# Hybrid transformer layer: windowed attention, chunked RWKV-style recurrence, gated feed-forward

A Trainium2 kernel in raw Bass, and a series of changes to it. Each change is traced through the code, then its result is given.

The kernel runs five engine streams in one `nc.Block()`, ordered against each other only by counted semaphores. SP loads weight tiles into `raw`, ACT and the GPSIMD engine split them into `whi` and `wlo`, and PE forms each dense product from three matmuls per 128-row step, mostly in two `dense` PSUM banks. Six further PSUM banks, `R[0]` to `R[5]`, serve the attention stage and then the recurrence, which handles `PAIRS` = 8 pairs of heads: block products, a five-level triangular inverse in `Y`, and a loop over 8 chunks. `Fill` places pieces of the dense work between these steps on PE, ACT and DVE. The two branches are then merged, and a gated feed-forward in `GROUPS_F` = 4 groups follows, with a last sum of squares over `facc`.

## The inputs

The reference program's inputs, by name, type and shape:

~~~text
x: float32 [1, 512, 2048]
norm_mix: float32 [1, 2048]
norm_ffn: float32 [1, 2048]
norm_final: float32 [2048]
w_in: float32 [1, 2048, 8992]
attn_sinks: float32 [1, 16]
tshift_mix: float32 [1, 3360]
decay_up: float32 [1, 64, 1024]
decay_bias: float32 [1, 1024]
iclr_up: float32 [1, 64, 1024]
iclr_bias: float32 [1, 1024]
gate_up: float32 [1, 160, 1024]
k_k: float32 [1, 1024]
k_a: float32 [1, 1024]
r_k: float32 [1, 16, 64]
lnx_w: float32 [1, 1024]
lnx_b: float32 [1, 1024]
vres_down: float32 [0, 2048, 32]
vres_mix: float32 [0, 32]
vres_up: float32 [0, 32, 1024]
vres_bias: float32 [0, 1024]
w_branch_attn: float32 [1, 1024, 2048]
w_branch_rwkv: float32 [1, 1024, 2048]
w_out: float32 [1, 2048, 2048]
ffn_gate: float32 [1, 2048, 5632]
ffn_up: float32 [1, 2048, 5632]
ffn_down: float32 [1, 5632, 2048]
~~~

## The kernel

This version passes the check below. Parts that the changes do not touch are left out, as marked.

~~~python
import math
from contextlib import ExitStack
import numpy as np
import concourse.bass as bass
from concourse import mybir
P = 128
D_MODEL, T_SEQ = 2048, 512
KD = D_MODEL // P
HEADS, HD = 16, 64
KV_HEADS = 4
GROUP = HEADS // KV_HEADS
WIDTH = HEADS * HD
KV_WIDTH = KV_HEADS * HD
PAIRS = WIDTH // P
BLOCK = 128
NB = T_SEQ // BLOCK
CHUNK = 64
CHUNKS = T_SEQ // CHUNK
LEVELS = 5
HALF = P // 2
LAMBDA = math.exp(-0.5)
DECAY_RANK, ICLR_RANK, GATE_RANK = 64, 64, 160
FFN_HIDDEN = -(-8 * D_MODEL // (3 * 256)) * 256
GROUPS_F = 4
FG = FFN_HIDDEN // P // GROUPS_F
NORM_EPS, LNX_EPS = 1e-5, 64e-5
SLOT = KD * P
DSLOT = FG * P
STAGES = KV_HEADS // 2
ATT_TILES = 2 + GROUP
LOW0 = STAGES * ATT_TILES
N_LOW = 3
RW0 = LOW0 + N_LOW
RW_TILES = 7
# ... lines 35 to 37 left out
FGRP = 2 * FG + KD
C_MUK, C_MUR, C_MUV, C_DB, C_IB, C_KK, C_KA, C_RK, C_LW, C_LB = range(10)
NCST = 10
UNITS = 2 * NB
ATT_FILL = ({"scores": 6, "probs": 4, "out": 2, "first": 0}, {"first": 8, "scores": 2, "probs": 1, "out": 2})
# ... lines 43 to 45 left out
FILL = {"prep": 2, "tok": 2, "solve": 2, "level_a": 2, "level_b": 1, "rhs": 2, "u": 2, "state": 1,
# ... lines 47 to 49 left out
def index(i, per, off):
    return i * per + off, off % 2, i * (per // 2) + off // 2
def ffn_index(g, i, off):
    off += FFN0
    return g * FGRP + i * 2 + off, off % 2, g * (FGRP // 2) + i + off // 2
class Arena:
    def __init__(self, nc, at):
        self.nc, self.at = nc, at
    def __call__(self, name, shape, dt=mybir.dt.float32):
        size = int(np.prod(shape)) * (1 if dt == mybir.dt.uint8 else 4)
        t = self.nc.alloc_sbuf_tensor_at(name, [P] + list(shape), dt, offset=self.at)
        self.at += -(-size // 32) * 32
        return t
def build_layer(nc, xT, w_slots, w_ups, w_gu, w_down, norms, pair_cst, low_mu,
                sinks, consts, scan_lq, level_masks, att_cst, out):
    f32, f32r, u8 = mybir.dt.float32, mybir.dt.float32r, mybir.dt.uint8
    ALU, ACT = mybir.AluOpType, mybir.ActivationFunctionType
    AX = mybir.AxisListType.X
    MUL, ADD, SUB = ALU.mult, ALU.add, ALU.subtract
    V, A, PE = nc.vector, nc.scalar, nc.tensor
    gates_dram = nc.dram_tensor("gates_dram", (4 * PAIRS, P, T_SEQ), f32, kind="Internal").ap()
    y_dram = nc.dram_tensor("y_dram", (2 * PAIRS, P, T_SEQ), f32, kind="Internal").ap()
    x2_dram = nc.dram_tensor("x2_dram", (KD, P, T_SEQ), f32, kind="Internal").ap()
# ... lines 73 to 89 left out
    X = start("X", [KD, T_SEQ])
# ... lines 91 to 124 left out
    Y = rw("Y", [2, NB, P])
# ... lines 126 to 130 left out
    S, SA = rw("S", [P]), rw("SA", [P])
# ... lines 132 to 148 left out
    merged_end = keep.at + 2 * KD * T_SEQ * 4
    fend = Arena(nc, merged_end + T_SEQ * 4)
    G_lo = fend("G_lo", [FG, T_SEQ], f32r)
    facc, fsq = fend("facc", [T_SEQ]), fend("fsq", [T_SEQ])
    assert ffn.at <= merged_end
    assert max(rw.at, att.at, early.at, late.at, fend.at) <= nc.sbuf_usable_end
    with ExitStack() as ctx:
        def sem(name):
            return ctx.enter_context(nc.semaphore(name))
        dense = [ctx.enter_context(nc.psum_tensor(f"dense{i}", [P, T_SEQ], f32)) for i in range(2)]
        R = [ctx.enter_context(nc.psum_tensor(f"work{i}", [P, T_SEQ], f32)) for i in range(6)]
        RA, RB = (R[3], R[5]), (R[4], R[0])
        RL = (R[2], R[0])
        raw_loaded = [sem(f"raw_loaded{s}") for s in range(2)]
        hi_ready, lo_ready = sem("hi_ready"), sem("lo_ready")
        tile_done = sem("tile_done")
        evacuated = sem("evacuated")
        cst_loaded, att_loaded, rw_loaded = sem("cst_loaded"), sem("att_loaded"), sem("rw_loaded")
        norms_loaded = sem("norms_loaded")
        x_loaded = [sem(f"x_loaded{g}") for g in range(KD // 2)]
        sq_ready, ss_done = sem("sq_ready"), sem("ss_done")
        sq_used = [sem("sq_used_even"), sem("sq_used_odd")]
        ms_ready, rms_ready = sem("ms_ready"), sem("rms_ready")
        h_hi_ready, h_lo_ready = sem("h_hi_ready"), sem("h_lo_ready")
        low_ready, shifted = sem("low_ready"), sem("shifted")
        zeroed = sem("zeroed")
        vt_done, vtok_ready = sem("vt_done"), sem("vtok_ready")
        scores_done, stats_ready, exp_done = sem("scores_done"), sem("stats_ready"), sem("exp_done")
        probs_ready, pt_done, pt_read = sem("probs_ready"), sem("pt_done"), sem("pt_read")
        pv_done, pv_read = sem("pv_done"), sem("pv_read")
        yatt_stored = sem("yatt_stored")
        ups_loaded = [sem(f"ups_loaded{s}") for s in range(2)]
        cp_ready, ups_done, up_read = sem("cp_ready"), sem("ups_done"), sem("up_read")
        cum_ready, exps_ready = sem("cum_ready"), sem("exps_ready")
        ksq_ready, kn_done, kn_read, kn_root = (
            sem("ksq_ready"), sem("kn_done"), sem("kn_read"), sem("kn_root"))
        prep_ready, bonus_done, bonus_read = sem("prep_ready"), sem("bonus_done"), sem("bonus_read")
        tok_done, tok_read, g_done, g_read = (
            sem("tok_done"), sem("tok_read"), sem("g_done"), sem("g_read"))
        l_read = sem("l_read")
        ln_done, ln_read, lv_done, lv_read = (
            sem("ln_done"), sem("ln_read"), sem("lv_done"), sem("lv_read"))
        x_done, x_read, w1_done, w1_read = (
            sem("x_done"), sem("x_read"), sem("w1_done"), sem("w1_read"))
        p2_done, p2_seen, p2_read = sem("p2_done"), sem("p2_seen"), sem("p2_read")
        m1_done, rhs_ready, m2_done, u_ready = (
            sem("m1_done"), sem("rhs_ready"), sem("m2_done"), sem("u_ready"))
        m3_done, s_ready, sa_ready = sem("m3_done"), sem("s_ready"), sem("sa_ready")
        y_done, y_ready = sem("y_done"), sem("y_ready")
        cen_done, cen_read = sem("cen_done"), sem("cen_read")
        var_done, var_read, var_root = sem("var_done"), sem("var_read"), sem("var_root")
        y_fin, y_stored = sem("y_fin"), sem("y_stored")
# ... lines 201 to 207 left out
        bank_read = sem("bank_read")
        x2_ready, x2sq_ready, x2_hi, x2_lo, acc_ready = (
            sem("x2_ready"), sem("x2sq_ready"), sem("x2_hi"), sem("x2_lo"), sem("acc_ready"))
        x2_stored = [sem(f"x2_stored{s}") for s in range(2)]
        ss2_done, ms2_ready, rms2_ready, rstd_ready = (
            sem("ss2_done"), sem("ms2_ready"), sem("rms2_ready"), sem("rstd_ready"))
        resid_loaded = sem("resid_loaded")
        gate_n_ready, silu_ready, hid_ready, g_hi_ready, g_lo_ready = (
            sem("gate_n_ready"), sem("silu_ready"), sem("hid_ready"), sem("g_hi_ready"),
            sem("g_lo_ready"))
        fin_ready, fsq_ready, out_ready, out_stored = (
            sem("fin_ready"), sem("fsq_ready"), sem("out_ready"), sem("out_stored"))
        def g_bank(w):
            return ((R[3], R[4]), (R[5], R[0]))[w % 2][w // 2 % 2]
        def by_block(ap):
            return ap.rearrange("p (t n) -> p t n", t=NB)
        def R_half(bank):
            return bank[:, 0:NB * HALF].rearrange("p (t n) -> p t n", t=NB)
        def second_halves(ap, level):
            dims = "p t" if len(ap.shape) == 3 else "p"
            split = ap.rearrange(f"{dims} (g two n) -> {dims} g two n", two=2, n=2 << level)
            return split[:, :, :, 1, :] if len(ap.shape) == 3 else split[:, :, 1, :]
        def wide(ap, n):
            return ap.unsqueeze(1).to_broadcast([P, n, ap.shape[-1]])
        def tile_of(buf, m):
            return buf[:, m, :] if isinstance(m, int) else buf[:, bass.ds(m, 1), :].rearrange(
                "p a n -> p (a n)")
        class Fill:
            def __init__(self, step, counts=FILL):
                self.pos, self.step, self.counts = 0, step, counts
            def __call__(self, place):
                for _ in range(self.counts[place]):
                    self.step(self.pos // KD, self.pos % KD)
                    self.pos += 1
        block = ctx.enter_context(nc.Block())
        @block.sync
        def _(sp):
            def load(ix, src=None, cols=SLOT):
                n, s, _ = ix
                src = w_slots[n] if src is None else src
                if not (isinstance(n, int) and n < 2):
                    sp.wait_ge(lo_ready, n - 1)
                sp.dma_start(raw[s][:, 0:cols], src).then_inc(raw_loaded[s], 16)
# ... lines 251 to 268 left out
            sp.dma_start(cp_all[:], pair_cst).then_inc(rw_loaded, 16)
            def load_pair(i, u, store=True):
                p = i * 2 + u
                sp.wait_ge(ups_done, p + 1)
                sp.dma_start(ups[u % 2][:], w_ups[p]).then_inc(ups_loaded[u % 2], 16)
                for j in range(RW_TILES):
                    load(index(i, 2 * RW_TILES, RW0 + 2 + u * RW_TILES + j))
                    if j == 0 and store:
                        sp.wait_ge(y_fin, p)
                        sp.dma_start(y_dram[p + PAIRS - 1], bonus[:]).then_inc(y_stored, 16)
# ... lines 279 to 316 left out
            def load_down(g):
                with sp.Fori(0, KD // 2) as i:
                    for u in range(2):
                        load(ffn_index(g, i, 2 * FG + u), w_down[g * KD + i * 2 + u], DSLOT)
# ... lines 321 to 344 left out
            def low_part(ix, cols=SLOT):
                n, s, _ = ix
                pool.wait_ge(hi_ready, n + 1)
                nc.gpsimd.tensor_tensor(wlo[s][:, 0:cols], raw[s][:, 0:cols],
                                        whi[s][:, 0:cols].bitcast(f32), SUB).then_inc(lo_ready, 1)
# ... lines 350 to 379 left out
        def _(act):
# ... lines 381 to 385 left out
            for s in range(2):
                act.sem_inc(gate_stored[s], 16)
                act.sem_inc(x2_stored[s], 16)
            def copy(dst, src, scale=1.0):
                return A.activation(dst, src, ACT.Copy, scale=scale)
            def split(ix, cols=SLOT):
                n, s, h = ix
                act.wait_ge(raw_loaded[s], h * 16 + 16)
                if not (isinstance(n, int) and n < 2):
                    act.wait_ge(tile_done, n - 1)
                copy(whi[s][:, 0:cols], raw[s][:, 0:cols]).then_inc(hi_ready, 1)
            act.wait_ge(norms_loaded, 16)
            def hi_part(k):
                act.wait_ge(x_loaded[k // 2], 16)
                copy(H_hi[:, k, :], X[:, k, :], norm_g[:, 0, k:k + 1]).then_inc(h_hi_ready, 1)
            def square(k):
                if k >= 4:
                    act.wait_ge(sq_used[k % 2], k // 2 - 1)
                A.activation(sq[k % 4][:], X[:, k, :], ACT.Square).then_inc(sq_ready, 1)
# ... lines 405 to 413 left out
            act.wait_ge(tile_done, 1)
            copy(kT[0][:, BLOCK:BLOCK + T_SEQ], dense[0][:]).then_inc(evacuated, 1)
            split(index(0, 2, 2))
            act.wait_ge(tile_done, 2)
            copy(vT[0][:], dense[1][:]).then_inc(evacuated, 1)
            act.wait_ge(ms_ready, 1)
            A.activation(rstd1[:], rstd1[:], ACT.Sqrt).then_inc(rms_ready, 1)
            for n in range(1, ATT_TILES):
                split(index(0, 2, n + 2))
            for g in range(STAGES):
                def next_tile(tile, k):
                    if k == KD - 1:
                        split(index(0, 2, FILL_TILE0[g] + tile + 2))
                fill = Fill(next_tile, ATT_FILL[g])
                def exps(w):
                    act.wait_ge(stats_ready, g * UNITS + w + 1)
                    for h in range(GROUP):
                        A.activation(probs[w % 2][:, h, :], probs[w % 2][:, h, :], ACT.Exp,
                                     bias=negmax[w % 2][:, h:h + 1],
                                     accum_out=rowsum[w % 2][:, h:h + 1])
                    A.activation(sinkexp[w % 2][:], sinkexp[w % 2][:], ACT.Exp).then_inc(exp_done, 1)
                act.wait_ge(vt_done, g + 1)
                act.wait_ge(zeroed, 2)
                copy(vtok[g][:, 1:NB + 1, :], by_block(R[0][:])).then_inc(vtok_ready, 1)
                exps(0)
                fill("first")
                for w in range(UNITS):
                    e, b = w // NB, w % NB
                    W = g * UNITS + w
# ... lines 443 to 445 left out
                    copy(pT[:, 0, :], R[5][:])
                    copy(pT[:, 1, :], R[0][:]).then_inc(pt_read, 1)
                    if w + 1 < UNITS:
                        exps(w + 1)
# ... lines 450 to 463 left out
            with act.Fori(0, PAIRS // 2) as i:
                for u in range(2):
                    p = i * 2 + u
                    c = cp[u]
                    def front_tile(j):
                        split(index(i, 2 * RW_TILES, RW0 + u * RW_TILES + j + 2))
# ... lines 470 to 486 left out
                    A.activation(icl[:], R[1][:], ACT.Sigmoid, bias=c[:, C_IB:C_IB + 1]
                                 ).then_inc(up_read, 1)
                    copy(gbuf[:], R[2][:]).then_inc(up_read, 1)
                    act.wait_ge(cum_ready, p + 1)
                    A.activation(a_in[:], csum[:], ACT.Exp, scale=-LAMBDA)
                    A.activation(zq[:, :, 0, :], zq[:, :, 0, :], ACT.Exp, scale=-LAMBDA)
                    A.activation(grow[:], csum[:], ACT.Exp, scale=LAMBDA).then_inc(exps_ready, 1)
                    front_tile(1)
                    act.wait_ge(kn_read, p + 1)
                    A.activation(tmp1[:], tmp1[:], ACT.Sqrt).then_inc(kn_root, 1)
                    front_tile(2)
                    fill("prep")
                    for bank, dst, count in ((R[1], btok, 1), (R[2], ktok, 2), (R[0], vtk, 3)):
                        act.wait_ge(tok_done, p * 3 + count)
                        copy(dst[:], by_block(bank[:])).then_inc(tok_read, 1)
                    fill("tok")
                    for w in range(2 * NB):
                        act.wait_ge(g_read, p * (2 * NB) + w + 1)
                        copy(Xi[:, w % 2, w // 2, :], g_bank(w)[:, 0:P]).then_inc(l_read, 1)
                    fill("solve")
                    for e in range(2):
                        act.wait_ge(ln_done, p * 2 + e + 1)
                        copy(Ln[:, e], by_block(RL[e][:])).then_inc(ln_read, 1)
                    act.wait_ge(lv_done, p + 1)
                    copy(lv[:], by_block(R[1][:])).then_inc(lv_read, 1)
                    for level in range(LEVELS):
                        for e in range(2):
                            act.wait_ge(x_done, p * (2 * LEVELS) + 2 * level + e + 1)
                            copy(Xi[:, e], by_block(RA[e][:])).then_inc(x_read, 1)
                            act.wait_ge(w1_done, p * (2 * LEVELS) + 2 * level + e + 1)
                            copy(W1[:, e], R_half(RB[e])).then_inc(w1_read, 1)
                        fill("level_a")
                        fill("level_b")
                    for n in range(CHUNKS):
                        t, lo = n // 2, CHUNK * (n % 2)
                        if n + 1 < CHUNKS:
                            end = n * CHUNK + CHUNK - 1
                            act.wait_ge(s_ready, p * CHUNKS + n + 1)
                            copy(SA[:], S[:], a_in[:, end:end + 1]).then_inc(sa_ready, 1)
                        act.wait_ge(m2_done, p * CHUNKS + n + 1)
                        copy(utok[lo:lo + CHUNK, t, :], R[3][lo:lo + CHUNK, 0:P]).then_inc(u_ready, 1)
                        if n:
                            fill("u")
# ... lines 530 to 533 left out
                    act.wait_ge(y_done, p + 1)
                    copy(csum[:], R[5][:]).then_inc(y_ready, 1)
                    fill("y")
                    act.wait_ge(cen_done, p + 1)
# ... lines 538 to 543 left out
            for k in range(KD - 1):
                act.wait_ge(ystage_loaded[k // 2], 16)
                copy(H_hi[:, k, :], ystage[:, k, :]).then_inc(yb_hi, 1)
            act.wait_ge(y_fin, PAIRS)
            copy(H_hi[:, KD - 1, :], bonus[:]).then_inc(yb_hi, 1)
            with act.Fori(0, KD // 2) as i:
                for u in range(2):
                    m = i * 2 + u
                    split(index(i, 2, MERGE0 + u + 2))
                    act.wait_ge(mrg_ready, m + 1)
                    copy(tile_of(M_hi, m), mrg[u][:]).then_inc(m_hi_ready, 1)
            with act.Fori(0, KD // 2) as i:
                for u in range(2):
# ... lines 557 to 559 left out
                    act.dma_start(x2_dram[m], x2[u][:]).then_inc(x2_stored[u], 16)
                    act.wait_ge(acc_ready, m + 1)
                    A.activation(sqx[:], x2[u][:], ACT.Square).then_inc(x2sq_ready, 1)
                    copy(tile_of(H_hi, m), x2[u][:], norm_g[:, 1, bass.ds(m, 1)]).then_inc(x2_hi, 1)
            act.wait_ge(ms2_ready, 1)
            A.activation(rstd[:], rstd[:], ACT.Sqrt).then_inc(rms2_ready, 1)
            def hidden(g, t, cols):
                for u in range(2):
                    if u == 1:
                        hn = g * FG + t
                        act.wait_ge(gate_n_ready, hn + 1)
                        A.activation(gate_s[:], gate_n[:], ACT.Silu).then_inc(silu_ready, 1)
                    split(ffn_index(g, t, u + 2), cols)
                    if u == 1:
                        act.wait_ge(hid_ready, hn + 1)
                        copy(tile_of(G_hi, t), hid[:]).then_inc(g_hi_ready, 1)
            def last_square(m):
                act.wait_ge(fin_ready, m + 1)
                act.wait_ge(acc_ready, m + KD + 1)
                A.activation(fsq[:], tile_of(resid, m), ACT.Square).then_inc(fsq_ready, 1)
            def hidden_tiles(g):
                with act.Fori(0, FG - 1) as t:
                    hidden(g, t, SLOT)
                hidden(g, FG - 1, DSLOT)
# ... lines 584 to 600 left out
        def _(dve):
# ... lines 602 to 604 left out
            def fence():
                V.drain()
# ... lines 607 to 635 left out
            def evacuate(dst, n, s):
                dve.wait_ge(tile_done, n + 1)
                V.tensor_tensor(dst, rstd1[:], dense[s][:], MUL).then_inc(evacuated, 1)
            def evacuate_qkv(g, j):
                n = g * ATT_TILES + j
                if j == 0:
                    evacuate(kT[g][:, BLOCK:BLOCK + T_SEQ], n, n % 2)
                elif j == 1:
                    evacuate(vT[g][:], n, n % 2)
                else:
                    dve.wait_ge(tile_done, n + 1)
                    V.scalar_tensor_tensor(qT[g][:, j - 2, :], dense[n % 2][:], HD ** -0.5, rstd1[:],
                                           MUL, MUL).then_inc(evacuated, 1)
            def shift(dst, mu, scratch=tmp1):
                fence()
                cur, prev = proj[:, 1:T_SEQ + 1], proj[:, 0:T_SEQ]
                V.tensor_tensor(scratch[:], prev, cur, SUB)
                fence()
                V.scalar_tensor_tensor(dst, scratch[:], mu, cur, MUL, ADD).then_inc(shifted, 1)
# ... lines 655 to 657 left out
            for g in range(STAGES):
                def next_tile(tile, k):
                    if k < KD - 1:
                        return
                    if g + 1 < STAGES:
                        evacuate_qkv(g + 1, tile)
                    else:
                        evacuate(proj[:, 1:T_SEQ + 1], LOW0 + tile, tile % 2)
                        shift(low[tile][:], lowmu[:, tile:tile + 1])
                fill = Fill(next_tile, ATT_FILL[g])
                def stats(w):
                    e, b = w // NB, w % NB
                    W = g * UNITS + w
# ... lines 671 to 712 left out
            with dve.Fori(0, PAIRS // 2) as i:
                for u in range(2):
# ... lines 715 to 719 left out
                    def gate_step(tile, k):
                        if k < KD - 1:
                            return
                        dve.wait_ge(gate_stored[tile % 2], (p * 2 + tile // 2) * 16 + 16)
                        evacuate(gout[tile % 2][:], n0 + 3 + tile, (s0 + 3 + tile) % 2)
# ... lines 725 to 736 left out
                    fence()
                    V.tensor_tensor(zn, by_block(csum[:]), by_block(grow[:]), SUB).then_inc(cum_ready, 1)
                    V.tensor_scalar(tmp2[:], icl[:], 1.0, col(C_KA), SUB, MUL)
                    fence()
# ... lines 741 to 755 left out
                    fence()
                    V.tensor_tensor(zn, zn, by_block(kkbuf[:]), MUL)
                    V.scalar_tensor_tensor(tmp1[:], icl[:], -1.0, kkbuf[:], MUL, MUL)
                    fence()
                    V.tensor_tensor(icl[:], tmp1[:], grow[:], MUL).then_inc(prep_ready, 1)
                    evacuate(proj[:, 1:T_SEQ + 1], n0 + 2, s0)
                    shift(vbuf[:], col(C_MUV))
                    V.tensor_copy(Y[:].rearrange("p e t n -> p (e t) n"), wide(ident, 2 * NB))
                    fence()
                    dve.wait_ge(bonus_done, p + 1)
                    dve.wait_ge(y_stored, p * 16 + 16)
                    V.tensor_tensor(bonus[:], vbuf[:], R[3][:], MUL).then_inc(bonus_read, 1)
                    fill("prep")
                    fill("tok")
                    for t in range(NB):
                        for e in range(2):
                            bank = g_bank(2 * t + e)
                            dve.wait_ge(g_done, p * (2 * NB) + 2 * t + e + 1)
                            V.tensor_tensor(lq[:, e, t].rearrange("p a b -> p (a b)"),
                                            bank[:, P:4 * P], lq_mask, MUL)
                            V.copy_predicated(Y[:, e, t, :], masks[:, 0:P], bank[:, 0:P]
                                              ).then_inc(g_read, 1)
                    fill("solve")
                    for level in range(LEVELS):
                        fill("level_a")
                        for e in range(2):
                            dve.wait_ge(p2_done, p * (2 * LEVELS) + 2 * level + e + 1)
                            dve.sem_inc(p2_seen, 1)
                            mask = masks[:, P + level * HALF:P + (level + 1) * HALF]
                            V.copy_predicated(
                                second_halves(Y[:, e], level),
                                wide(mask, NB).rearrange("p t (g n) -> p t g n", n=2 << level),
                                R_half(RA[e]).rearrange("p t (g n) -> p t g n", n=2 << level)
                            ).then_inc(p2_read, 1)
                        fill("level_b")
                    V.memset(S[:], 0.0).then_inc(s_ready, 1)
                    for n in range(CHUNKS):
                        t, lo = n // 2, CHUNK * (n % 2)
                        dve.wait_ge(m1_done, p * CHUNKS + n + 1)
                        if n == 0:
                            dve.wait_ge(lv_read, p + 1)
                        V.tensor_tensor(rhs[lo:lo + CHUNK, t, :], lv[lo:lo + CHUNK, t, :],
                                        R[2][lo:lo + CHUNK, 0:P], ADD).then_inc(rhs_ready, 1)
                        if n:
                            fill("u")
# ... lines 801 to 844 left out
            with dve.Fori(0, KD // 2) as i:
                for u in range(2):
# ... lines 847 to 850 left out
                    dve.wait_ge(tile_done, m + OUT0 + 1)
                    V.tensor_tensor(x2[u][:], xin[u][:], bank[:], ADD).then_inc(bank_read, 1)
                    V.drain().then_inc(x2_ready, 1)
                    dve.wait_ge(x2sq_ready, m + 1)
                    V.tensor_tensor(sqacc[:], sqacc[:], sqx[:], ADD).then_inc(acc_ready, 1)
                    dve.wait_ge(x2_hi, m + 1)
                    V.scalar_tensor_tensor(tile_of(H_lo, m), x2[u][:], norm_g[:, 1, bass.ds(m, 1)],
                                           tile_of(H_hi, m).bitcast(f32), MUL, SUB
                                           ).then_inc(x2_lo, 1)
            dve.wait_ge(ss2_done, 1)
            V.tensor_scalar(rstd[:], R[2][:], 1.0 / D_MODEL, NORM_EPS, MUL, ADD).then_inc(ms2_ready, 1)
            dve.wait_ge(rms2_ready, 1)
# ... lines 863 to 879 left out
            def down_tile(g, i, u):
                n, s, _ = ffn_index(g, i, 2 * FG + u)
                m = i * 2 + u
                dve.wait_ge(tile_done, n + 1)
                V.tensor_tensor(tile_of(resid, m), tile_of(resid, m), dense[s][:], ADD
                                ).then_inc(bank_read, 1)
# ... lines 886 to 894 left out
            with dve.Fori(0, KD // 2) as i:
                for u in range(2):
                    m = i * 2 + u
                    down_tile(GROUPS_F - 1, i, u)
                    V.drain().then_inc(fin_ready, 1)
                    dve.wait_ge(fsq_ready, m + 1)
                    V.tensor_tensor(facc[:], facc[:], fsq[:], ADD).then_inc(acc_ready, 1)
            dve.wait_ge(ss2_done, 2)
            V.tensor_scalar(rstd[:], R[2][:], 1.0 / D_MODEL, NORM_EPS, MUL, ADD).then_inc(ms2_ready, 1)
            dve.wait_ge(rms2_ready, 2)
# ... lines 905 to 910 left out
        def _(pe):
            pe.sem_inc(pt_done, 2)
            pe.sem_inc(pv_done, 1)
            pe.sem_inc(ups_done, 2)
            def steps(s, bank, ks, first, last, hi=H_hi, lo=H_lo, w0=0):
                for k in ks:
                    wk = slice((k - w0) * P, (k - w0 + 1) * P)
                    PE.matmul(bank[:], whi[s][:, wk], hi[:, k, :], start=(k == first), stop=False)
                    PE.matmul(bank[:], whi[s][:, wk], lo[:, k, :], start=False, stop=False)
                    done = PE.matmul(bank[:], wlo[s][:, wk], hi[:, k, :], start=False, stop=(k == last))
                return done
            def front_tile(ix):
                n, s, _ = ix
                pe.wait_ge(lo_ready, n + 1)
                pe.wait_ge(evacuated, n + 1)
                steps(s, dense[s], range(KD), 0, KD - 1).then_inc(tile_done, 1)
# ... lines 927 to 946 left out
            for g in range(STAGES):
                def next_tile(tile, k):
                    n, s, _ = index(0, 2, FILL_TILE0[g] + tile)
                    if k == 0:
                        pe.wait_ge(lo_ready, n + 1)
                        pe.wait_ge(evacuated, n + 1)
                    done = steps(s, dense[s], [k], 0, KD - 1)
                    if k == KD - 1:
                        done.then_inc(tile_done, 1)
                fill = Fill(next_tile, ATT_FILL[g])
                def scores(w):
                    e, b = w // NB, w % NB
                    pe.wait_ge(pv_read, g * UNITS + w + 1)
                    rows = slice(e * HD, e * HD + HD)
                    for h in range(GROUP):
                        done = PE.matmul(
                            R[1 + 2 * (w % 2) + h // 2][:, (h % 2) * 2 * BLOCK:(h % 2 + 1) * 2 * BLOCK],
                            qT[g][rows, h, b * BLOCK:(b + 1) * BLOCK],
                            kT[g][rows, b * BLOCK:(b + 2) * BLOCK], start=True, stop=True)
                    done.then_inc(scores_done, 1)
# ... lines 967 to 973 left out
                for w in range(UNITS):
                    e, b = w // NB, w % NB
                    W = g * UNITS + w
# ... lines 977 to 997 left out
            with pe.Fori(0, PAIRS // 2) as i:
                for u in range(2):
                    p = i * 2 + u
                    heads = [slice(e * HD, e * HD + HD) for e in range(2)]
                    def tile_ix(j):
                        return index(i, 2 * RW_TILES, RW0 + u * RW_TILES + j)
                    def gate_step(tile, k):
                        n, s, _ = tile_ix(3 + tile)
                        if k == 0:
                            pe.wait_ge(lo_ready, n + 1)
                            pe.wait_ge(evacuated, n + 1)
                        done = steps(s, dense[s], [k], 0, KD - 1)
                        if k == KD - 1:
                            done.then_inc(tile_done, 1)
# ... lines 1012 to 1026 left out
                    pe.wait_ge(ksq_ready, p + 1)
                    PE.matmul(R[3][:], head_ones, tmp1[:], start=True, stop=True).then_inc(kn_done, 1)
                    front_tile(tile_ix(2))
                    fill("prep")
                    pe.wait_ge(prep_ready, p + 1)
                    PE.matmul(R[3][:], head_ones, tmp2[:], start=True, stop=True).then_inc(bonus_done, 1)
                    for bank, src in ((R[1], icl), (R[2], kap), (R[0], vbuf)):
                        if src is vbuf:
                            pe.wait_ge(shifted, p * 3 + N_LOW + 3)
                        for t in range(NB):
                            done = PE.transpose(bank[:, t * P:(t + 1) * P], src[:, t * P:(t + 1) * P],
                                                ident)
                        done.then_inc(tok_done, 1)
                    fill("tok")
                    pe.wait_ge(bonus_read, p + 1)
                    pe.wait_ge(tok_read, p * 3 + 3)
                    for t in range(NB):
                        for e in range(2):
                            w = 2 * t + e
                            bank = g_bank(w)
                            if w >= 4:
                                pe.wait_ge(l_read, p * (2 * NB) + w - 3)
                            tok = slice(t * P, (t + 1) * P)
                            both = zq[heads[e], t].rearrange("p a n -> p (a n)")
                            PE.matmul(bank[:, 0:2 * P], icl[heads[e], tok], both, start=True, stop=True)
                            PE.matmul(bank[:, 2 * P:4 * P], kap[heads[e], tok], both,
                                      start=True, stop=True).then_inc(g_done, 1)
                    fill("solve")
                    pe.wait_ge(g_read, (p + 1) * (2 * NB))
                    for t in range(NB):
                        for e in range(2):
                            done = PE.matmul(R[1][:, t * P + e * HD:t * P + e * HD + HD],
                                             lq[:, e, t, 1, :], vtk[:, t, heads[e]],
                                             start=True, stop=True)
                    done.then_inc(lv_done, 1)
                    pe.wait_ge(l_read, (p + 1) * (2 * NB))
                    for e in range(2):
                        for t in range(NB):
                            done = PE.transpose(RL[e][:, t * P:(t + 1) * P], Xi[:, e, t, :], ident)
                        done.then_inc(ln_done, 1)
                    for level in range(LEVELS):
                        done_l = p * (2 * LEVELS) + 2 * level
                        for e in range(2):
                            if level:
                                pe.wait_ge(p2_read, done_l - 2 + e + 1)
                            for t in range(NB):
                                done = PE.transpose(RA[e][:, t * P:(t + 1) * P], Y[:, e, t, :], ident)
                            done.then_inc(x_done, 1)
                            if not level:
                                pe.wait_ge(ln_read, p * 2 + e + 1)
                            for t in range(NB):
                                if level < LEVELS - 1:
                                    done = PE.matmul(RB[e][:, t * HALF:(t + 1) * HALF], Ln[:, e, t, :],
                                                     second_halves(Y[:, e, t, :], level),
                                                     start=True, stop=True)
                                    continue
                                for lo in (0, CHUNK):
                                    mid, c0 = lo + CHUNK // 2, t * HALF + lo // 2
                                    done = PE.matmul(RB[e][lo:mid, c0:c0 + CHUNK // 2],
                                                     Ln[:, e, t, lo:mid],
                                                     Y[:, e, t, mid:lo + CHUNK], start=True, stop=True)
                            done.then_inc(w1_done, 1)
                        fill("level_a")
                        for e in range(2):
                            pe.wait_ge(x_read, done_l + e + 1)
                            pe.wait_ge(w1_read, done_l + e + 1)
                            for t in range(NB):
                                if level < LEVELS - 1:
                                    done = PE.matmul(RA[e][:, t * HALF:(t + 1) * HALF], Xi[:, e, t, :],
                                                     W1[:, e, t, :], start=True, stop=True)
                                    continue
                                for lo in (0, CHUNK):
                                    mid, c0 = lo + CHUNK // 2, t * HALF + lo // 2
                                    done = PE.matmul(RA[e][lo:mid, c0:c0 + CHUNK // 2],
                                                     Xi[:, e, t, lo:mid],
                                                     W1[:, e, t, lo // 2:mid - lo // 2],
                                                     start=True, stop=True)
                            done.then_inc(p2_done, 1)
                        fill("level_b")
                    pe.wait_ge(p2_read, (p + 1) * (2 * LEVELS))
                    for n in range(CHUNKS):
                        t, lo = n // 2, CHUNK * (n % 2)
                        here = slice(lo, lo + CHUNK)
                        pe.wait_ge(s_ready, p * CHUNKS + n + 1)
                        PE.matmul(R[2][here, 0:P], zq[:, t, 0, here], S[:], start=True, stop=True
                                  ).then_inc(m1_done, 1)
                        PE.matmul(R[5][:, t * P + lo:t * P + lo + CHUNK], S[:], zq[:, t, 1, here],
                                  start=(n % 2 == 0), stop=False, skip_group_check=True)
                        fill("rhs")
                        pe.wait_ge(rhs_ready, p * CHUNKS + n + 1)
                        for e in range(2):
                            done = PE.matmul(R[3][here, heads[e]], Y[:, e, t, here],
                                             rhs[:, t, heads[e]], start=True, stop=True)
                        done.then_inc(m2_done, 1)
                        fill("u")
                        pe.wait_ge(u_ready, p * CHUNKS + n + 1)
                        if n + 1 < CHUNKS:
                            PE.matmul(R[4][:, 0:P], btok[here, t, :], utok[here, t, :],
                                      start=True, stop=False)
                            PE.matmul(R[4][:, 0:P], ktok[here, t, :], vtk[here, t, :],
                                      start=False, stop=True).then_inc(m3_done, 1)
                        if n % 2:
                            for e in range(2):
# ... lines 1130 to 1138 left out
                    pe.wait_ge(y_ready, p + 1)
                    PE.matmul(R[0][:], head_center, csum[:], start=True, stop=True).then_inc(cen_done, 1)
                    fill("center")
                    pe.wait_ge(cen_read, p + 2)
                    PE.matmul(R[1][:], head_mean, tmp1[:], start=True, stop=True).then_inc(var_done, 1)
            pe.wait_ge(evacuated, MERGE0 + 2)
            pe.wait_ge(cen_read, PAIRS + 1)
# ... lines 1146 to 1149 left out
            def merge_steps(u, half, ks):
                lo_done, flag = ((attn_lo, attn_half), (rwkv_lo, tile_done))[half]
                for k in ks:
                    pe.wait_ge(lo_done, k + 1)
                    done = steps((MERGE0 + u) % 2, halves[u][half], [half * PAIRS + k],
                                 half * PAIRS, half * PAIRS + PAIRS - 1)
                    if k == PAIRS - 1:
                        done.then_inc(flag, 1)
# ... lines 1158 to 1162 left out
            with pe.Fori(1, KD // 2) as i:
                for u in range(2):
# ... lines 1165 to 1167 left out
                    for half, flag in ((0, attn_half), (1, tile_done)):
                        ks = range(half * PAIRS, (half + 1) * PAIRS)
                        steps(s, halves[u][half], ks, ks[0], ks[-1]).then_inc(flag, 1)
            def later_tile(ix, ks=KD, hi=H_hi, lo=H_lo):
                n, s, _ = ix
                pe.wait_ge(lo_ready, n + 1)
                pe.wait_ge(bank_read, n - OUT0 + 1)
                steps(s, dense[s], range(ks), 0, ks - 1, hi, lo).then_inc(tile_done, 1)
            def tile_as_ready(ix, ready, count, depth=KD, hi=H_hi, lo=H_lo):
                n, s, _ = ix
                pe.wait_ge(lo_ready, n + 1)
                pe.wait_ge(bank_read, n - OUT0 + 1)
                pe.wait_ge(ready, count - 1)
                steps(s, dense[s], range(depth - 1), 0, depth - 1, hi, lo)
                pe.wait_ge(ready, count)
                steps(s, dense[s], [depth - 1], 0, depth - 1, hi, lo).then_inc(tile_done, 1)
            tile_as_ready(index(0, 2, OUT0), m_lo_ready, KD, KD, M_hi, M_lo)
            later_tile(index(0, 2, OUT0 + 1), KD, M_hi, M_lo)
# ... lines 1186 to 1188 left out
            def down_tiles(g):
                tile_as_ready(ffn_index(g, 0, 2 * FG), g_lo_ready, g * FG + FG, FG, G_hi, G_lo)
                later_tile(ffn_index(g, 0, 2 * FG + 1), FG, G_hi, G_lo)
                with pe.Fori(1, KD // 2) as i:
                    for u in range(2):
                        later_tile(ffn_index(g, i, 2 * FG + u), FG, G_hi, G_lo)
            tile_as_ready(ffn_index(0, 0, 0), x2_lo, KD)
            PE.matmul(R[2][:], ones, sqacc[:], start=True, stop=True).then_inc(ss2_done, 1)
            later_tile(ffn_index(0, 0, 1))
            with pe.Fori(1, FG) as t:
                for u in range(2):
                    later_tile(ffn_index(0, t, u))
            down_tiles(0)
            with pe.Fori(1, GROUPS_F) as g:
                with pe.Fori(0, FG) as t:
                    for u in range(2):
                        later_tile(ffn_index(g, t, u))
                down_tiles(g)
            pe.wait_ge(acc_ready, 2 * KD + 1)
            PE.matmul(R[2][:], ones, facc[:], start=True, stop=True).then_inc(ss2_done, 1)
def _tiles(w):
    k, n = w.shape
    return np.ascontiguousarray(w.reshape(k // P, P, n // P, P).transpose(2, 1, 0, 3)).reshape(n // P, P, k)
def _shape_constants():
    i = np.arange(P)
    eye = np.eye(P, dtype=np.float32)
    head = (i[:, None] // HD == i[None, :] // HD).astype(np.float32)
    consts = np.stack([eye, np.ones((P, P), np.float32), head, head / HD, eye - head / HD], 1)
    s, t = i[:, None], i[None, :]
    same = s // CHUNK == t // CHUNK
    lq_mask = np.stack([same & (t >= s), same & (t > s), same & (t >= s)], 1).astype(np.float32)
    scan = np.broadcast_to((np.arange(T_SEQ) % CHUNK != 0).astype(np.float32), (P, T_SEQ))
    scan_lq = np.concatenate([scan, lq_mask.reshape(P, 3 * P)], 1)
    levels = []
    for l in range(LEVELS + 1):
        cols = t[:, (i >> l) % 2 == 1] if l else t
        levels.append((s // (2 << l) == cols // (2 << l)) & ((s >> l) % 2 == 0)
# ... lines 1226 to 1235 left out
def kernel(**inputs):
# ... lines 1237 to 1285 left out
    args = {n: nc.dram_tensor(n, v.shape, mybir.dt.from_np(v.dtype), kind="ExternalInput").ap()
            for n, v in arrays.items()}
    out = nc.dram_tensor("out", (KD, P, T_SEQ), mybir.dt.float32, kind="ExternalOutput").ap()
# ... lines 1289 to 1292 left out
~~~

## The check

Each version is built for the chip and then run in the instruction-level simulator with its race detector on. The run must end, and the outputs must be finite and agree with the reference within bounds. A version can fail by a data race (a PSUM bank conflict among them), a semaphore race, a deadlock, NaN or inf, wrong values, a read of memory that it has not written, or a refusal by the build. The simulator fills memory that was never written with NaN and refuses most reads of bytes that still belong to an earlier tile.

## Change 1, to the kernel above

~~~diff
--- before.py
+++ after.py
@@ -1051,8 +1051,15 @@
                             PE.matmul(bank[:, 0:2 * P], icl[heads[e], tok], both, start=True, stop=True)
                             PE.matmul(bank[:, 2 * P:4 * P], kap[heads[e], tok], both,
                                       start=True, stop=True).then_inc(g_done, 1)
+                    for e in range(2):
+                        for t in range(NB):
+                            tok = slice(t * P, (t + 1) * P)
+                            done = PE.matmul(R[1 + e][:, tok], zq[heads[e], t, 0, :], icl[heads[e], tok],
+                                             start=True, stop=True)
+                        done.then_inc(ln_done, 1)
                     fill("solve")
                     pe.wait_ge(g_read, (p + 1) * (2 * NB))
+                    pe.wait_ge(ln_read, p * 2 + 2)
                     for t in range(NB):
                         for e in range(2):
                             done = PE.matmul(R[1][:, t * P + e * HD:t * P + e * HD + HD],
~~~

PE now also multiplies `zq` by `icl` into `R[1 + e]`, raising `ln_done`, and waits on `ln_read` before the `lv` matmuls; the transposes into `RL` stay. Two things are to be checked: whether each `ln_done` count ACT waits for means that `RL[e]` holds the block meant for `Ln`, and whether the new `ln_read` wait can be met before PE's later instructions run.

ACT waits for `ln_done` at `p * 2 + e + 1` and then reads `RL[e]`: `R[2]` for `e` = 0, `R[0]` for `e` = 1. PE now raises `ln_done` twice in the new loop and twice more after the `RL` transposes, four per pair against waits that advance by two. In pair 0, count 1 comes from the `e` = 0 products, which lie in `R[1]`. PE goes on without a wait to `e` = 1, whose four matmuls write `R[1 + e]` = `R[2]`. Count 1 places ACT behind the `e` = 0 matmuls only, so its copy of `R[2]` is unordered with those writes.

A second fault follows: count 2 sends ACT to `R[0]`, which holds the `w` = 7 products, and the real transposes raise 3 and 4, which pair 1 takes for its own. That gives wrong values, but the collision comes with the first copy.

The new wait for `ln_read` at `p * 2 + 2` can be met. ACT's copies need counts that PE has raised before reaching it, and PE's `fill("solve")` stands ahead of it too.

Verdict: it fails with a data race.

Result: the version failed with a data race.

~~~text
PsumBankConflict: PSUM bank conflict (core 0): Activation READ(work2) and the earlier PE WRITE(work2) both use PSUM bank 4, partitions 0-31, and nothing orders them: the earlier instruction is PE instruction #1152 and engine Activation is only synchronized with PE instructions through #1148. Two engines may not access one 2048-byte PSUM bank within the same 32-partition quadrant at the same time, reads included and whether or not their bytes overlap (here partitions 0-127 on PE and 0-127 on Activation): the bank is one single-ported RAM per partition and the hardware does not arbitrate. On trn2 the NEFF runs to completion and NRT reports TRAINIUM_NC_ERROR_TYPE_PSUM_COLLISION (NRT_EXEC_COMPLETED_WITH_ERR, code 1004), a colliding read can return corrupted data and a colliding Activation or DVE write is mostly dropped; measured for every pairing of a PE write, an Activation read or write and a DVE read or write in one block, clean across quadrants and across banks. Order the two with a semaphore wait, or put them on different banks. (neuron-cc's scheduler fences such pairs, in a pass concourse does not run; Tile serializes the accesses to each PSUM bank.)
[cut]
~~~

## Change 2, to the kernel above

~~~diff
--- before.py
+++ after.py
@@ -158,7 +158,6 @@
         dense = [ctx.enter_context(nc.psum_tensor(f"dense{i}", [P, T_SEQ], f32)) for i in range(2)]
         R = [ctx.enter_context(nc.psum_tensor(f"work{i}", [P, T_SEQ], f32)) for i in range(6)]
         RA, RB = (R[3], R[5]), (R[4], R[0])
-        RL = (R[2], R[0])
         raw_loaded = [sem(f"raw_loaded{s}") for s in range(2)]
         hi_ready, lo_ready = sem("hi_ready"), sem("lo_ready")
         tile_done = sem("tile_done")
@@ -185,7 +184,6 @@
         prep_ready, bonus_done, bonus_read = sem("prep_ready"), sem("bonus_done"), sem("bonus_read")
         tok_done, tok_read, g_done, g_read = (
             sem("tok_done"), sem("tok_read"), sem("g_done"), sem("g_read"))
-        l_read = sem("l_read")
         ln_done, ln_read, lv_done, lv_read = (
             sem("ln_done"), sem("ln_read"), sem("lv_done"), sem("lv_read"))
         x_done, x_read, w1_done, w1_read = (
@@ -217,8 +215,6 @@
             sem("g_lo_ready"))
         fin_ready, fsq_ready, out_ready, out_stored = (
             sem("fin_ready"), sem("fsq_ready"), sem("out_ready"), sem("out_stored"))
-        def g_bank(w):
-            return ((R[3], R[4]), (R[5], R[0]))[w % 2][w // 2 % 2]
         def by_block(ap):
             return ap.rearrange("p (t n) -> p t n", t=NB)
         def R_half(bank):
@@ -500,13 +496,10 @@
                         act.wait_ge(tok_done, p * 3 + count)
                         copy(dst[:], by_block(bank[:])).then_inc(tok_read, 1)
                     fill("tok")
-                    for w in range(2 * NB):
-                        act.wait_ge(g_read, p * (2 * NB) + w + 1)
-                        copy(Xi[:, w % 2, w // 2, :], g_bank(w)[:, 0:P]).then_inc(l_read, 1)
-                    fill("solve")
                     for e in range(2):
                         act.wait_ge(ln_done, p * 2 + e + 1)
-                        copy(Ln[:, e], by_block(RL[e][:])).then_inc(ln_read, 1)
+                        copy(Ln[:, e], by_block(R[1 + e][:])).then_inc(ln_read, 1)
+                    fill("solve")
                     act.wait_ge(lv_done, p + 1)
                     copy(lv[:], by_block(R[1][:])).then_inc(lv_read, 1)
                     for level in range(LEVELS):
@@ -769,7 +762,7 @@
                     fill("tok")
                     for t in range(NB):
                         for e in range(2):
-                            bank = g_bank(2 * t + e)
+                            bank = ((R[3], R[4]), (R[5], R[0]))[e][t % 2]
                             dve.wait_ge(g_done, p * (2 * NB) + 2 * t + e + 1)
                             V.tensor_tensor(lq[:, e, t].rearrange("p a b -> p (a b)"),
                                             bank[:, P:4 * P], lq_mask, MUL)
@@ -1043,27 +1036,29 @@
                     for t in range(NB):
                         for e in range(2):
                             w = 2 * t + e
-                            bank = g_bank(w)
+                            bank = ((R[3], R[4]), (R[5], R[0]))[e][t % 2]
                             if w >= 4:
-                                pe.wait_ge(l_read, p * (2 * NB) + w - 3)
+                                pe.wait_ge(g_read, p * (2 * NB) + w - 3)
                             tok = slice(t * P, (t + 1) * P)
                             both = zq[heads[e], t].rearrange("p a n -> p (a n)")
                             PE.matmul(bank[:, 0:2 * P], icl[heads[e], tok], both, start=True, stop=True)
                             PE.matmul(bank[:, 2 * P:4 * P], kap[heads[e], tok], both,
                                       start=True, stop=True).then_inc(g_done, 1)
+                    for e in range(2):
+                        for t in range(NB):
+                            tok = slice(t * P, (t + 1) * P)
+                            done = PE.matmul(R[1 + e][:, tok], zq[heads[e], t, 0, :], icl[heads[e], tok],
+                                             start=True, stop=True)
+                        done.then_inc(ln_done, 1)
                     fill("solve")
                     pe.wait_ge(g_read, (p + 1) * (2 * NB))
+                    pe.wait_ge(ln_read, p * 2 + 2)
                     for t in range(NB):
                         for e in range(2):
                             done = PE.matmul(R[1][:, t * P + e * HD:t * P + e * HD + HD],
                                              lq[:, e, t, 1, :], vtk[:, t, heads[e]],
                                              start=True, stop=True)
                     done.then_inc(lv_done, 1)
-                    pe.wait_ge(l_read, (p + 1) * (2 * NB))
-                    for e in range(2):
-                        for t in range(NB):
-                            done = PE.transpose(RL[e][:, t * P:(t + 1) * P], Xi[:, e, t, :], ident)
-                        done.then_inc(ln_done, 1)
                     for level in range(LEVELS):
                         done_l = p * (2 * LEVELS) + 2 * level
                         for e in range(2):
~~~

`Ln` now comes from direct matmuls of `zq` and `icl` into `R[1 + e]`, replacing the copies into `Xi` and the transposes, and `l_read`, `g_bank` and `RL` are removed. Two things are to be checked: whether the new products equal the former transposes block by block, and whether the `g_read`, `tok_read` and `ln_read` waits order every reuse of the `R` banks.

Formerly `bank[:, 0:P]` held `icl[heads[e], tok]` transposed times `zq[heads[e], t, 0, :]`: element [s, j] is the sum over 64 rows of icl[k, s] · zq[k, j]. ACT copied it to `Xi[:, e, t, :]` and PE transposed it into columns `t * P:(t + 1) * P`. The new matmul swaps the operands, so element [j, s] is the same sum, written to the same columns `tok`. ACT reads `R[1 + e]`, the bank PE wrote.

The inline tuple uses `[e][t % 2]`, on PE and DVE alike. DVE is now the only reader of these banks here. Bank `w - 4` is released by `g_read` at `w - 3`, the wait PE makes. `tok_read` at `p * 3 + 3` frees `R[1]` and `R[2]` before the new products. `ln_read` at `p * 2 + 2` frees `R[1]` before the `lv` matmuls, and `g_read` at `(p + 1) * (2 * NB)` frees `R[3]`, `R[4]`, `R[5]` and `R[0]` for the levels.

Matmuls complete in program order (the Trainium skill, TensorE), so each `ln_done` covers its four blocks, raised before PE waits for `ln_read`.

Verdict: it passes the check.

Result: the version passed the check.

## Change 3, on top of change 2

~~~diff
--- before.py
+++ after.py
@@ -158,6 +158,7 @@
         dense = [ctx.enter_context(nc.psum_tensor(f"dense{i}", [P, T_SEQ], f32)) for i in range(2)]
         R = [ctx.enter_context(nc.psum_tensor(f"work{i}", [P, T_SEQ], f32)) for i in range(6)]
         RA, RB = (R[3], R[5]), (R[4], R[0])
+        RL = (R[2], R[0])
         raw_loaded = [sem(f"raw_loaded{s}") for s in range(2)]
         hi_ready, lo_ready = sem("hi_ready"), sem("lo_ready")
         tile_done = sem("tile_done")
@@ -1067,35 +1068,18 @@
                             for t in range(NB):
                                 done = PE.transpose(RA[e][:, t * P:(t + 1) * P], Y[:, e, t, :], ident)
                             done.then_inc(x_done, 1)
-                            if not level:
-                                pe.wait_ge(ln_read, p * 2 + e + 1)
                             for t in range(NB):
-                                if level < LEVELS - 1:
-                                    done = PE.matmul(RB[e][:, t * HALF:(t + 1) * HALF], Ln[:, e, t, :],
-                                                     second_halves(Y[:, e, t, :], level),
-                                                     start=True, stop=True)
-                                    continue
-                                for lo in (0, CHUNK):
-                                    mid, c0 = lo + CHUNK // 2, t * HALF + lo // 2
-                                    done = PE.matmul(RB[e][lo:mid, c0:c0 + CHUNK // 2],
-                                                     Ln[:, e, t, lo:mid],
-                                                     Y[:, e, t, mid:lo + CHUNK], start=True, stop=True)
+                                done = PE.matmul(RB[e][:, t * HALF:(t + 1) * HALF], Ln[:, e, t, :],
+                                                 second_halves(Y[:, e, t, :], level),
+                                                 start=True, stop=True)
                             done.then_inc(w1_done, 1)
                         fill("level_a")
                         for e in range(2):
                             pe.wait_ge(x_read, done_l + e + 1)
                             pe.wait_ge(w1_read, done_l + e + 1)
                             for t in range(NB):
-                                if level < LEVELS - 1:
-                                    done = PE.matmul(RA[e][:, t * HALF:(t + 1) * HALF], Xi[:, e, t, :],
-                                                     W1[:, e, t, :], start=True, stop=True)
-                                    continue
-                                for lo in (0, CHUNK):
-                                    mid, c0 = lo + CHUNK // 2, t * HALF + lo // 2
-                                    done = PE.matmul(RA[e][lo:mid, c0:c0 + CHUNK // 2],
-                                                     Xi[:, e, t, lo:mid],
-                                                     W1[:, e, t, lo // 2:mid - lo // 2],
-                                                     start=True, stop=True)
+                                done = PE.matmul(RA[e][:, t * HALF:(t + 1) * HALF], Xi[:, e, t, :],
+                                                 W1[:, e, t, :], start=True, stop=True)
                             done.then_inc(p2_done, 1)
                         fill("level_b")
                     pe.wait_ge(p2_read, (p + 1) * (2 * LEVELS))
~~~

The last level's separate 32-row matmuls give way to the full-width form of the other levels, the `ln_read` wait at level 0 is dropped, and `RL` is defined. Two things are to be checked: whether the full-width products agree with the separate ones wherever `copy_predicated` updates `Y`, and whether `Ln` is complete and `R[0]` free before the first matmuls into `RB`.

At level 4 `second_halves` has `n` = 32 and takes columns `mid:lo + CHUNK` of both chunks, landing at the former `c0`. The full-width product into `RB` thus contains the former rows `lo:mid` with the same 128-row sums, plus other rows. In the second product, row i sums Xi[k, i] · W1[k, c], and Xi[k, i] is Y[i, k]. `Y` starts as `ident`, and masks up to `l` = 4 need row and column in one block of `2 << l`, at most 32. For i in `lo:mid`, entries with k outside are exact zeros, so the extra finite `W1` rows add nothing. The `l` = 5 mask needs the same 64-block and `(s >> l) % 2 == 0`, which is rows `lo:mid`, so no other row reaches `Y`.

In the version it starts from, PE waits for `ln_read` at `p * 2 + 2` before the `lv` matmuls, so both `Ln` copies precede the levels. `RB` is `R[4]` and `R[0]`, last holding products for `w` = 6 and 7. DVE read these, and `g_read` at `(p + 1) * (2 * NB)` covers that. `RL` only names a tuple.

Verdict: it passes the check.

Result: the version passed the check.
